# A change to a kernel

A Trainium2 kernel in raw Bass. Each change is traced through the code before it is run; then its result is given, and at the end why.

## The inputs

From the reference program:

~~~python
D_MODEL = 1024
BATCH = 1
SEQ = 1024
DEPTH = 1
ATT_HEADS = 8
ATT_HEAD_DIM = 64
ATT_WIDTH = ATT_HEADS * ATT_HEAD_DIM
Q_BLOCK = 128
FORGET_BIAS_CENTER = 2.0
GM_GROUPS = 4
GM_GROUP_DIM = 128
GM_WIDTH = GM_GROUPS * GM_GROUP_DIM
GM_CHUNK = 128
PEER_HEADS = 8
PEER_KEY_DIM = 256
PEER_HALF = PEER_KEY_DIM // 2
N_KEYS = 128
N_EXPERTS = N_KEYS * N_KEYS
PEER_TOPK = 16
PEER_TOK_BLOCK = 128
IN_COLS = 3 * ATT_WIDTH + ATT_HEADS + 2 * GM_WIDTH + 2 * D_MODEL
SPLIT_POINTS = (ATT_WIDTH, 2 * ATT_WIDTH, 3 * ATT_WIDTH, 3 * ATT_WIDTH + ATT_HEADS,
                3 * ATT_WIDTH + ATT_HEADS + 2 * GM_WIDTH,
                3 * ATT_WIDTH + ATT_HEADS + 2 * GM_WIDTH + D_MODEL)
EPS = 1e-6
kernel_name = "fox_gmlp_peer_adaln_hybrid"
_drawn_inputs = setup_inputs
def setup_inputs(seed: int = 0) -> dict:
    key = jax.random.key(seed)
    ks = jax.random.split(key, 20)
    nrm = jax.random.normal
    L, D = DEPTH, D_MODEL
    return {
        "x": nrm(ks[0], (BATCH, SEQ, D), jnp.float32),
        "c": nrm(ks[1], (BATCH, D), jnp.float32),
        "w_mod": nrm(ks[2], (L, D, 6 * D), jnp.float32) * (0.5 * D ** -0.5),
        "b_mod": nrm(ks[3], (L, 6 * D), jnp.float32) * 0.02,
        "norm1_g": 1.0 + 0.05 * nrm(ks[4], (L, D), jnp.float32),
        "w_in": nrm(ks[5], (L, D, IN_COLS), jnp.float32) * D ** -0.5,
        "b_forget": FORGET_BIAS_CENTER + 0.5 * nrm(ks[6], (L, ATT_HEADS), jnp.float32),
        "ln_v_g": 1.0 + 0.05 * nrm(ks[7], (L, GM_WIDTH), jnp.float32),
        "w_spatial": nrm(ks[8], (L, GM_GROUPS, GM_CHUNK, GM_CHUNK), jnp.float32) * GM_CHUNK ** -0.5,
        "b_spatial": 1.0 + 0.1 * nrm(ks[9], (L, GM_GROUPS, GM_CHUNK), jnp.float32),
        "w_branch_a": nrm(ks[10], (L, ATT_WIDTH, D), jnp.float32) * ATT_WIDTH ** -0.5,
        "w_branch_b": nrm(ks[11], (L, GM_WIDTH, D), jnp.float32) * GM_WIDTH ** -0.5,
        "w_out": nrm(ks[12], (L, D, D), jnp.float32) * D ** -0.5,
        "norm2_g": 1.0 + 0.05 * nrm(ks[13], (L, D), jnp.float32),
        "w_query": nrm(ks[14], (L, D, PEER_HEADS * PEER_KEY_DIM), jnp.float32) * D ** -0.5,
        "sub_keys": nrm(ks[15], (L, PEER_HEADS, 2, N_KEYS, PEER_HALF), jnp.float32) * PEER_HALF ** -0.5,
        "expert_u": nrm(ks[16], (L, N_EXPERTS, D), jnp.float32) * D ** -0.5,
        "expert_v": nrm(ks[17], (L, N_EXPERTS, D), jnp.float32) * PEER_HEADS ** -0.5,
        "final_g": 1.0 + 0.05 * nrm(ks[18], (D,), jnp.float32),
    }
def setup_inputs(seed=0):
    import zlib
    import numpy as np
    out = dict(_drawn_inputs(seed))
    spreads = {}
    factors = {'b_mod': 3.358,
     'norm1_g': 4.522,
     'b_forget': 2.716,
     'ln_v_g': 8.0,
     'b_spatial': 4.318,
     'norm2_g': 14.066}
    for name, (base, spread) in spreads.items():
        noise = np.random.default_rng([zlib.crc32(name.encode()), seed]).standard_normal(out[name].shape)
        drawn = base * np.exp(spread * noise) if base else spread * noise
        out[name] = __import__('jax').numpy.asarray(drawn.astype(out[name].dtype))
    for name, factor in factors.items():
        out[name] = (out[name] * factor).astype(out[name].dtype)
    return out
~~~

## The kernel

This version passes the check below. Parts that the changes do not touch are left out, as marked.

~~~python
from contextlib import ExitStack
import concourse.bass as bass
from concourse import mybir
F32 = mybir.dt.float32
F32R = mybir.dt.float32r
BF16 = mybir.dt.bfloat16
F16 = mybir.dt.float16
U32 = mybir.dt.uint32
ALU = mybir.AluOpType
ACT = mybir.ActivationFunctionType
AX = mybir.AxisListType
P = 128
D = 1024
SEQ = 1024
KD = D // P
TT = SEQ // P
HALF = 512
NH, DH = 8, 64
# ... lines 19 to 21 left out
PH, TOPK, NKEYS = 8, 16, 128
# ... lines 23 to 25 left out
CW = 256
# ... lines 27 to 30 left out
GATHERED = 3
DENSE = SEQ - GATHERED * P
# ... lines 33 to 37 left out
RETRIEVE = "retrieve"
KEEP = 16512
class Core:
    def __init__(self, nc, ctx):
        self.nc, self.ctx, self.kept = nc, ctx, KEEP
        self.early, self.early_sems = ExitStack(), []
        self.second, self.second_sems = ExitStack(), []
        self.psum = ctx.enter_context(nc.psum_tensor("psum", [P, 8, HALF], F32))
        self.bank = [self.psum[:, n, :] for n in range(8)]
    def sem(self, name, lasting=False):
        stack, sems = {False: (self.early, self.early_sems), RETRIEVE: (self.second, self.second_sems)}.get(lasting, (None, None))
        s = (stack or self.ctx).enter_context(self.nc.semaphore(name))
        if stack:
            sems.append(s)
        return s
    def sems(self, name, n, lasting=False):
        return [self.sem(f"{name}{k}", lasting) for k in range(n)]
# ... lines 55 to 57 left out
    def clear_second(self, pool):
        for s in self.second_sems:
            pool.sem_clear(s)
# ... lines 61 to 74 left out
    def at(self, name, kb, shape, dt=F32):
        return self.nc.alloc_sbuf_tensor_at(name, shape, dt, offset=BASE + int(kb * KB))
    def dram(self, name, shape, dt=F32):
        return self.nc.dram_tensor(name, shape, dt, kind="Internal").ap()
def times(eng, n, start=0):
# ... lines 80 to 85 left out
    def __init__(self, core, name, kb_hi, kb_lo, shape):
        self.hi = core.at(name + "_hi", kb_hi, shape, F32R)
        self.lo = core.at(name + "_lo", kb_lo, shape, F32R)
# ... lines 89 to 91 left out
    def __init__(self, core, tag, raw, hi, lo, cw=CW, free=4, lasting=False):
        self.FREE = free
        self.raw = [core.at(f"{tag}_raw{s}", raw[s], [P, KD, cw]) for s in range(2)]
        self.halves = [Halves(core, f"{tag}_w{s}", hi[s], lo[s], [P, KD, cw]) for s in range(2)]
        self.loaded = core.sems(f"{tag}_loaded", 2, lasting)
        self.hi_done = core.sems(f"{tag}_hi_done", 2, lasting)
        self.lo_done = core.sems(f"{tag}_lo_done", 2, lasting)
        self.products = core.sem(f"{tag}_products", lasting)
        self.evicted = core.sem(f"{tag}_evicted", lasting)
    def load(self, sp, s, i, parts, ahead=False):
        if not ahead:
            sp.wait_ge(self.hi_done[s], i + 1)
            sp.wait_ge(self.lo_done[s], i + 1)
        for k, src in parts:
            n = src.shape[0] // P
            sp.dma_start(self.raw[s][:, k:k + n, :], src.rearrange("(k p) n -> p k n", p=P)).then_inc(self.loaded[s], 16)
# ... lines 108 to 121 left out
    def channels_unit(self, nc, pe, bank, s, nb, x, half, unit, kbs=range(KD), xk=0):
# ... lines 123 to 133 left out
def split(nc, hi, lo, src):
    nc.vector.tensor_copy(hi, src)
    nc.vector.drain()
    return nc.vector.tensor_tensor(lo, src, hi.bitcast(F32), ALU.subtract)
# ... lines 138 to 146 left out
    def __init__(self, core, tag, xs, kb_xn, kb_squares, kb_tmp, kb_sums):
        self.xs, self.xn = xs, core.at(f"{tag}_xn", kb_xn, [P, TT, D])
        self.squares = core.at(f"{tag}_squares", kb_squares, [P, D])
        self.tmp = [core.at(f"{tag}_tmp{k}", kb_tmp + 2 * k, [P, HALF]) for k in range(4)]
        self.ss, self.root, self.rstd = (core.at(f"{tag}_s{k}", kb_sums + k / 8, [P, TT]) for k in range(3))
        self.ss_done, self.ms_done, self.root_done, self.xn_done, self.turned, self.affine, self.halved, self.saved = (
            core.sem(f"{tag}_{n}") for n in ("ss_done", "ms_done", "root_done", "xn_done", "turned", "affine", "halved", "saved"))
# ... lines 154 to 175 left out
        self.nc, self.core, self.t = nc, core, t
        self.x, self.w_a, self.w_b, self.w_out, self.x2_dram = x, w_a, w_b, w_out, x2_dram
        self.y, self.yb_hi, self.yb_lo, self.m, self.h2 = y, yb_hi, yb_lo, m, h2
        self.raw = [core.at(f"mg_raw{s}", 168 + 8 * s, [P, KD, CW]) for s in range(2)]
        self.halves = [Halves(core, f"mg_w{s}", 136 - 8 * s, 152 - 8 * s, [P, KD, CW]) for s in range(2)]
        places = ((136, 152), (128, 144), (0, 8), (16, 24))
        self.out_halves = [Halves(core, f"ro_w{c}", *places[c], [P, KD, CW]) for c in range(self.NC)]
        self.gate = [core.at(f"mg_gate{b}", 184 + 8 * b, [P, 2, SEQ]) for b in range(2)]
# ... lines 184 to 191 left out
        self.products, self.evicted = core.sem("mg_products"), core.sem("mg_evicted")
# ... lines 193 to 197 left out
        self.x2_done, self.squared, self.averaged, self.rooted, self.xn_done, self.turned, self.affine, self.halved = (
            core.sem(f"ro_{n}") for n in ("x2_done", "squared", "averaged", "rooted", "xn_done", "turned", "affine", "halved"))
# ... lines 200 to 372 left out
        def turn(tile):
            pe.wait_ge(self.xn_done, tile + 1)
            if tile >= 2:
                pe.wait_ge(self.affine, tile - 1)
            for k in range(KD):
                last = nc.tensor.transpose(self.core.bank[4 + 2 * (tile % 2) + k // 4][:, (k % 4) * P:(k % 4 + 1) * P],
                                           self.xn[tile % 2][:, k * P:(k + 1) * P], self.t.ident[:])
            last.then_inc(self.turned, 1)
# ... lines 381 to 402 left out
def front(nc, core, t, x, c_in, b_mod, norm1_g, norm2_g, ln_v_g, b_forget, norm, ring, ring_g, w_in, w_mod, w_spatial, b_spatial,
# ... lines 404 to 430 left out
    stored, qk_hi = core.sems("pj_stored", 4, True), core.sem("pj_qk_hi")
    ws_in, bs_in, wm_in = core.sem("gm_ws_in"), core.sem("gm_bs_in"), core.sems("gm_wm_in", 2)
    turned, var_done, root_done, wt_done, vn_done, mixed, read = (
        core.sem(f"gm_{n}") for n in ("turned", "var_done", "root_done", "wt_done", "vn_done", "mixed", "read"))
# ... lines 435 to 440 left out
    first = [sum(slot[3] for slot in slots[:n]) for n in range(len(slots) + 1)]
    at_slot = {kind: [n for n, slot in enumerate(slots) if slot[0] == kind][-1] for kind, _, _, _ in groups}
    GV, F, V, LAST = at_slot["gv"], at_slot["f"], at_slot["v"], len(slots) - 1
    TILES = 4 * D // CW
# ... lines 445 to 461 left out
    def place(u):
        return u // TT, u // TT % 2, TT - 1 - u % TT
# ... lines 464 to 473 left out
    with nc.Block() as block:
# ... lines 475 to 893 left out
        def _(act):
# ... lines 895 to 966 left out
            def exp(u):
# ... lines 968 to 971 left out
                nc.scalar.activation(prob[u % 4][:, 0:n], prob[u % 4][:, 0:n], ACT.Exp, bias=neg[:, u % 4:u % 4 + 1],
                                     scale=DH ** -0.5, accum_out=total[:, u % 4:u % 4 + 1]).then_inc(exped, 1)
# ... lines 974 to 1004 left out
        def _(pool):
# ... lines 1006 to 1008 left out
            nc.gpsimd.iota(t.iota16[:], pattern=[[1, TOPK]], base=0, channel_multiplier=0,
                           allow_small_or_imprecise_dtypes=True)
            pool.wait_ge(idsem, 3)
            nc.gpsimd.affine_select(out=t.ident[:], in_=t.ident[:], compare_op=ALU.not_equal, fill=1.0, base=0,
                                    pattern=[[-1, P]], channel_multiplier=1).then_inc(consts, 1)
            nc.gpsimd.affine_select(out=t.mask[:], in_=t.mask[:], compare_op=ALU.is_ge, fill=NEG, base=0,
                                    pattern=[[-1, P]], channel_multiplier=1).then_inc(consts, 1)
            nc.gpsimd.affine_select(out=t.tri[:], in_=t.tri[:], compare_op=ALU.is_ge, fill=0.0, base=0,
                                    pattern=[[1, P]], channel_multiplier=-1).then_inc(consts, 1)
            for use in range(2 * QK_USES):
# ... lines 1019 to 1021 left out
                pool.dma_start(t.qk_dram[0, rows_at, (j // 2) * HALF:(j // 2 + 1) * HALF], staged_r[use % 2][:].bitcast(F32)).then_inc(stored[use % 2], 16)
                pool.wait_ge(ring.evicted, first[QK + c] + j + 1 + ring.FREE)
                pool.dma_start(t.qk_dram[1, rows_at, (j // 2) * HALF:(j // 2 + 1) * HALF],
                               staged_r[2 + use % 2][:].bitcast(F32)).then_inc(stored[2 + use % 2], 16)
            for r in range(2 * GATE_SLOTS):
                pool.wait_ge(ring_g.evicted, r + 1 + ring_g.FREE)
                pool.dma_start(t.gate_dram[(r // 2) * P:(r // 2 + 1) * P, (r % 2) * HALF:(r % 2 + 1) * HALF],
# ... lines 1029 to 1035 stand in the diff
        self.u_rows = expert_u[0].rearrange("(i j) d -> j i d", j=NKEYS)
        self.dram = core.dram("ahead_dram", [self.BLOCKS, P, 2, HD])
        self.turn_bank, self.hide_bank = core.bank[0:2], core.bank[2:4]
        self.un_in, self.stored = core.sems("ah_un_in", 2, True), core.sems("ah_stored", 2, True)
        self.turned, self.hi_out, self.left, self.lo_out, self.hidden, self.gelued = (
            core.sem(f"ah_{n}", True) for n in ("turned", "hi_out", "left", "lo_out", "hidden", "gelued"))
    def place(self, tag, kb_un, kb_g):
        self.un = [self.core.at(f"ah_un_{tag}{m}", kb_un + 4 * m, [P, D]) for m in range(2)]
        self.g = [self.core.at(f"ah_g_{tag}{m}", kb_g + 1.25 * m, [P, HD]) for m in range(2)]
    def ut(self, hh, m, q):
        return hh[:, 4 * q:4 * q + 4, DENSE + m * P:DENSE + (m + 1) * P]
    def load(self, sp, n, m):
        sp.wait_ge(self.turned, n * 2 + 2)
        sp.dma_start(self.un[m][:], self.u_rows[:, bass.ds(n * 8 + 7, 1), :].rearrange("j a d -> j (a d)")).then_inc(self.un_in[m], 16)
    def store(self, sp, n, half):
        sp.wait_ge(self.gelued, n * 2 + (half + 3))
        sp.dma_start(self.dram[bass.ds(n, 1), :, half, :].rearrange("a e t -> e (a t)"), self.g[half][:]).then_inc(self.stored[half], 16)
    def turn(self, pe, n, m, pair):
# ... lines 1054 to 1061 left out
    def leave(self, pe, n, m):
        for q in range(2):
            pe.wait_ge(self.hi_out, n * 2 + (q + 1))
            self.nc.tensor.matmul(self.turn_bank[q].rearrange("p (k n) -> p k n", k=4), self.t.minus[:], self.ut(self.h.hi, m, q),
                                  start=False, stop=True, skip_group_check=True).then_inc(self.left, 1)
    def hide(self, pe, n, m, half):
        pe.wait_ge(self.lo_out, n * 2 + 4)
        pe.wait_ge(self.gelued, n * 2 + (half + 1))
        at, to = slice(DENSE + m * P, DENSE + (m + 1) * P), slice(half * HD, (half + 1) * HD)
        ops = [(a[:, k, at], b[:, k, to]) for a, b in ((self.h.lo, self.h.hi), (self.h.hi, self.h.lo), (self.h.hi, self.h.hi)) for k in range(KD)]
# ... lines 1072 to 1083 stand in the diff
                                      ACT.Copy).then_inc(self.lo_out, 1)
    def gelu(self, act, n, half, first=False):
        act.wait_ge(self.hidden, n * 2 + (half + 5))
        if not first:
            act.wait_ge(self.stored[half], n * 16)
        self.nc.scalar.activation(self.g[half][:], self.hide_bank[half][:, 0:HD], ACT.Gelu_apprx_tanh).then_inc(self.gelued, 1)
# ... lines 1090 to 1095 left out
def retrieve(nc, core, t, ring, sk, sk_in, w_query, h, pick_i, pick_j, gate, ahead, h_rows):
    sk_t = core.at("rt_sk_t", 80, [P, 2 * PH, NKEYS])
    q = [core.at(f"rt_q{s}", 128 + 8 * s, [P, 2, SEQ]) for s in range(2)]
    sc = [core.at(f"rt_sc{s}", 144 + 8 * s, [P, TT, 2, NKEYS]) for s in range(2)]
    rest = core.at("rt_rest", 160, [P, TT, 2, NKEYS])
    NSUM = TOPK + 7 * 8 + 8
# ... lines 1102 to 1105 left out
    best, place = core.at("rt_best", 199, [P, TT, TOPK]), core.at("rt_place", 199.5, [P, TT, TOPK], U32)
# ... lines 1107 to 1111 left out
    placed, apart, hot_done, picked = (core.sem(f"rt_{n}", lasting=RETRIEVE) for n in ("placed", "apart", "hot_done", "picked"))
# ... lines 1113 to 1116 left out
    JOBS = ahead.TAIL
    with nc.Block() as block:
        @block.sync
        def _(sp):
# ... lines 1121 to 1134 left out
        def _(pool):
# ... lines 1136 to 1155 left out
        def _(pe):
# ... lines 1157 to 1162 left out
            with pe.Fori(0, NPAIR) as i:
                for s in range(2):
                    ring.ready(pe, s, i)
                    for half in range(2):
# ... lines 1167 to 1169 left out
                        for m in range(2 * half, 2 * half + 2):
                            pe.wait_ge(sc_copied, i * 8 + (s * 4 + m + 1))
                            for k in range(4):
                                tt, p = 2 * m + k // 2, k % 2
# ... lines 1174 to 1198 left out
        def _(act):
# ... lines 1200 to 1243 left out
            exponentials(NPAIR - 2, 1)
            one_hot(NPAIR - 2, 1)
            chunk(NPAIR - 1, 1, last=True)
# ... lines 1247 to 1261 stand in the diff
            def top16(values, rest, top, top_i, then=None):
                for r in range(len(values)):
                    nc.vector.max(top[r][:, 0:8], values[r])
# ... lines 1265 to 1286 left out
            def combine(s):
# ... lines 1288 to 1295 left out
                left = rest[:].rearrange("p t q k -> p (t q k)")[:, 0:TT * NSUM].rearrange("p (t n) -> p t n", t=TT)
# ... lines 1297 to 1347 left out
            dve.sem_inc(ring.lo_done[0], 1)
# ... lines 1349 to 1351 left out
            locate(0)
            with dve.Fori(0, NPAIR - 1) as i:
                for s in range(2):
# ... lines 1355 to 1503 stand in the diff
    NKEPT = 4
    NU = 2 * (DENSE // P) - NKEPT
    PERIOD = 4
    PER = 4 * PERIOD - 2
# ... lines 1508 to 1515 stand in the diff
    ch = [Halves(core, f"ex_c{s}", 64 + 10 * s, 69 + 10 * s, [P, 2, DENSE]) for s in range(2)]
# ... lines 1517 to 1524 stand in the diff
    un_in, vn_in, w_in = core.sem("ex_un_in"), core.sem("ex_vn_in"), core.sems("ex_w_in", 2)
    u_row_in, v_row_in = core.sems("ex_u_row_in", 3), core.sems("ex_v_row_in", 3)
    turned, u_hi, u_lo, v_hi, v_lo, hidden, gelued, weighed, c_hi, c_lo, summed, added = (
        core.sem(f"ex_{n}") for n in ("turned", "u_hi", "u_lo", "v_hi", "v_lo", "hidden", "gelued", "weighed", "c_hi", "c_lo",
                                      "summed", "added"))
    row_used, dotted, dot_gelued, pre_in, cleared, indexed, carried = (
        core.sem(f"ex_{n}") for n in ("row_used", "dotted", "dot_gelued", "pre_in", "cleared", "indexed", "carried"))
    g_rows = g_row[:].rearrange("p n g -> p (n g)")
    def units(j):
        return 2 if j % PERIOD == PERIOD - 1 else 4
    def before(i, j, n):
        return i * PER + (j // PERIOD * PER + 4 * (j % PERIOD) + n)
    def rows_in(c, k):
        return c * 32 + 16 * (k // 3 + 1)
# ... lines 1539 to 1547 stand in the diff
        sp.wait_ge(v_lo, c + PRIME)
        sp.dma_start(vn[:], v_rows[:, bass.ds(c * 2, 2), :]).then_inc(vn_in, 16)
    def load_w(sp, c, s):
        sp.wait_ge(c_lo, c * 4 + (PRIME - 4))
        sp.dma_start(w[s][:].rearrange("p b n -> p (b n)"),
                     t.w_dram[bass.ds(c, 1)].rearrange("c j b n -> j (c b n)")).then_inc(w_in[s], 16)
# ... lines 1554 to 1557 left out
    HIDE_BANKS, TURN_BANKS, SHARE_BANKS, at = [], [], [], 0
# ... lines 1559 to 1570 left out
    assert at % 4 == 0
    LAST_SHARE_BANKS, at = {}, 0
    for j in range(PERIOD):
        at += (units(j + 1) if j < PERIOD - 1 else 0) + (units(j + 2) if j < PERIOD - 2 else 0)
        LAST_SHARE_BANKS[j] = [(at + n) % 4 for n in range(NU)]
        at += NU
# ... lines 1577 to 1587 stand in the diff
                load_w(sp, c + 2, j % 2)
                load_u(sp, i, j + 2)
                if j == 1:
                    load_pre(sp, i)
                load_v(sp, c + 1)
            with sp.Fori(0, NI) as i:
# ... lines 1594 to 1599 left out
        def _(pool):
# ... lines 1601 to 1603 left out
            def refill(c, s, slot, all_rows, to, col, done):
# ... lines 1605 to 1607 left out
                pool.sem_inc(carried, 1)
                gather(all_rows, to[col % 3], s, col, done[col % 3])
            def rows(c, s, last=False):
                for k in range(3):
                    refill(c, s, 2 * k + 1, u_all, u_row, 3 + k, u_row_in)
                    refill(c, s, 2 * k + 2, v_all, v_row, k, v_row_in)
                for k in range(3):
# ... lines 1615 to 1620 stand in the diff
                gather(u_all, u_row[k], 2, k, u_row_in[k])
            with pool.Fori(0, NSTEP // 2 - 1) as i:
# ... lines 1623 to 1626 left out
        @block.tensor
        def _(pe):
# ... lines 1629 to 1634 stand in the diff
                for k in range(4):
                    kb = (q % 2) * 4 + k
                    last = nc.tensor.transpose(core.bank[bank][:, k * P:(k + 1) * P], un[:, q // 2, kb * P:(kb + 1) * P], t.ident[:])
                last.then_inc(turned, 1)
            def hide(n, bank):
                e, half = n // 2, n % 2
                ops = [(ut(a, e, k), b[:, k, half * HD:(half + 1) * HD])
                       for a, b in ((h.lo, h.hi), (h.hi, h.lo), (h.hi, h.hi)) for k in range(KD)]
                for m, (lhsT, rhs) in enumerate(ops):
                    last = nc.tensor.matmul(core.bank[bank][:, 0:HD], lhsT, rhs, start=m == 0, stop=m == len(ops) - 1)
                last.then_inc(hidden, 1)
            def share(s, n, out, kept):
                tt, dh = n // 2, n % 2
# ... lines 1648 to 1663 left out
            def step(i, j, held, hiding=True, turning=True):
# ... lines 1665 to 1670 left out
                if hiding:
                    u_split(i, j + 1)
                    for n in range(units(j + 1)):
                        hide(n, take("hide", j + 1, n))
                pe.wait_ge(c_lo, i * (4 * PERIOD) + (4 * j + 4 + PRIME))
                pe.wait_ge(v_hi, i * PERIOD + (j + 1 + PRIME))
                pe.wait_ge(v_lo, i * PERIOD + (j + 1 + PRIME))
                for n in range(NU):
                    share(s, NKEPT + n, core.bank[take("share", j, n)], False)
                    if turning and n < units(j + 2):
# ... lines 1681 to 1686 stand in the diff
            for n in range(4):
                hide(n, n)
            for q in range(4):
                freed(0, ("hide", 0, q))
                turn(0, 1, q, q)
# ... lines 1692 to 1701 left out
        @block.scalar
        def _(act):
            act.sem_inc(u_hi, PRIME)
# ... lines 1705 to 1710 stand in the diff
                    nc.scalar.activation(ut(h.hi, q // 2, (q % 2) * 4, 4), core.bank[banks[q]].rearrange("p (k n) -> p k n", k=4),
                                         ACT.Copy).then_inc(u_hi, 1)
            def split_v(c):
                act.wait_ge(vn_in, c * 16 + 16)
                act.wait_ge(summed, c * NU + PRIME)
                nc.scalar.activation(vh.hi[:], vn[:], ACT.Copy).then_inc(v_hi, 1)
            def gelu(i, j, banks):
# ... lines 1718 to 1735 left out
            def step(i, j, turning=True, final=False):
# ... lines 1737 to 1748 left out
                if not final:
                    indices(c + 1, (j + 1) % 2, 2 * ROWS if turning or j < PERIOD - 2 else ROWS)
                if turning:
                    gelu(i, j + 2, HIDE_BANKS[(j + 1) % PERIOD])
# ... lines 1753 to 1758 stand in the diff
            gelu(0, 1, HIDE_BANKS[0])
            with act.Fori(0, NI) as i:
# ... lines 1761 to 1764 left out
        @block.vector
        def _(dve):
            dve.sem_inc(u_lo, PRIME)
            dve.sem_inc(v_lo, PRIME)
# ... lines 1769 to 1777 stand in the diff
                                        ut(h.hi, q // 2, (q % 2) * 4, 4).bitcast(F32), ALU.subtract).then_inc(u_lo, 1)
            def split_v(c):
                dve.wait_ge(v_hi, c + (1 + PRIME))
                nc.vector.tensor_tensor(vh.lo[:], vn[:], vh.hi[:].bitcast(F32), ALU.subtract).then_inc(v_lo, 1)
# ... lines 1782 to 1821 left out
            def add(i, j, turning=True):
# ... lines 1823 to 1840 left out
                    row_dot(c, 5)
                    row_add(c, 2)
# ... lines 1843 to 1848 stand in the diff
            split_v(0)
            weigh(0, 1, 0, dots=0)
            def step(i, j):
                c = i * PERIOD + j
                add(i, j)
# ... lines 1854 to 1868 left out
def finish(nc, core, t, final_g, acc, out):
# ... lines 1870 to 1874 left out
    scaled, summed, squared, averaged, rooted, normed, stored = (
        core.sem(f"fi_{n}") for n in ("scaled", "summed", "squared", "averaged", "rooted", "normed", "stored"))
    with nc.Block() as block:
        @block.sync
        def _(sp):
# ... lines 1880 to 1889 left out
        def _(pool):
            pool.wait_ge(g_in[0], 16)
            for c in range(3, TT, 2):
                nc.gpsimd.tensor_tensor(acc[:, c, :], acc[:, c, :], g2[:], ALU.mult).then_inc(scaled, 1)
        @block.vector
        def _(dve):
# ... lines 1896 to 1926 left out
        def _(act):
# ... lines 1928 to 1937 left out
def decoder_layer(nc, x, c, w_mod, b_mod, norm1_g, w_in, b_forget, ln_v_g, w_spatial, b_spatial, w_branch_a, w_branch_b,
          w_out, norm2_g, w_query, sub_keys, expert_u, expert_v, final_g, out):
    with ExitStack() as ctx:
        core = Core(nc, ctx)
        t = core
        t.ident, t.ident_bf = core.keep("ident", [P, P]), core.keep("ident_bf", [P, P], BF16)
# ... lines 1944 to 1965 left out
        h2 = Halves(core, "h2", 32, 96, [P, KD, SEQ])
# ... lines 1967 to 1979 left out
        pick_i, pick_j, gate = (core.at(f"pick{k}", 184 + 4 * k, [P, TT, P]) for k in range(3))
        ahead = Ahead(nc, core, t, expert_u, h2)
        ahead.place("rt", 24, 0)
# ... lines 1983 to 1996 stand in the diff
def kernel(**inputs):
    import numpy as np
# ... lines 1999 to 2010 left out
~~~

## The check

Each version is built for the chip and then run in the instruction-level simulator with its race detector on. The run must end, and the outputs must be finite and agree with the reference within bounds. A version can fail by a data race, a semaphore race, a deadlock, NaN or inf, wrong values, a read of memory that it has not written, or a refusal by the build. The simulator fills memory that was never written with NaN and refuses most reads of bytes that still belong to an earlier tile.

## Change 1, to the kernel above

~~~diff
--- before.py
+++ after.py
@@ -1029,7 +1029,7 @@
                                staged[r % 4][:]).then_inc(stored[r % 4], 16)
             middle.gpsimd(pool)
 class Ahead:
-    TAIL, EACH, END = 4, 2, 2
+    TAIL = 4
     BLOCKS = NKEYS // 8
     def __init__(self, nc, core, t, expert_u, h):
         self.nc, self.core, self.t, self.h = nc, core, t, h
@@ -1072,12 +1072,13 @@
         for i, (lhsT, rhs) in enumerate(ops):
             last = self.nc.tensor.matmul(self.hide_bank[half][:, 0:HD], lhsT, rhs, start=i == 0, stop=i == len(ops) - 1)
         last.then_inc(self.hidden, 1)
-    def split(self, act, n, m):
+    def upper(self, act, n, m):
         for q in range(2):
             act.wait_ge(self.turned, n * 2 + (q + 5))
             act.wait_ge(self.hidden, n * 2 + 2)
             self.nc.scalar.activation(self.ut(self.h.hi, m, q), self.turn_bank[q].rearrange("p (k n) -> p k n", k=4),
                                       ACT.Copy).then_inc(self.hi_out, 1)
+    def lower(self, act, n, m):
         for q in range(2):
             act.wait_ge(self.left, n * 2 + (q + 1))
             self.nc.scalar.activation(self.ut(self.h.lo, m, q), self.turn_bank[q].rearrange("p (k n) -> p k n", k=4),
@@ -1247,15 +1248,18 @@
             for n in range(2 * GATHERED):
                 act.wait_ge(h_turned, n + 1)
                 nc.scalar.activation(h_rows[:, n // 2, (n % 2) * HALF:(n % 2 + 1) * HALF], core.bank[4 + n % 4], ACT.Copy).then_inc(h_copied, 1)
-            ahead.split(act, 0, 0)
+            ahead.upper(act, 0, 0)
+            ahead.lower(act, 0, 0)
             exponentials(NPAIR - 1, 0)
-            ahead.split(act, 1, 1)
+            ahead.upper(act, 1, 1)
+            ahead.lower(act, 1, 1)
             one_hot(NPAIR - 1, 0)
             for n in range(JOBS):
                 for half in range(2):
                     ahead.gelu(act, n, half, first=n == 0)
                 if n + 2 < JOBS:
-                    ahead.split(act, n + 2, n % 2)
+                    ahead.upper(act, n + 2, n % 2)
+                    ahead.lower(act, n + 2, n % 2)
             exponentials(NPAIR - 1, 1)
         @block.vector
         def _(dve):
@@ -1355,149 +1359,145 @@
                     head(i * 2 + (s + 1), 1 - s)
             head(LAST, 1)
             conclude(LAST, 1, alone=True)
-def scatter(nc, core, t, pick_i, pick_j, gate, g_row, g_gate, ahead):
-    G, B = 16, t.WB
-    NG = B // G
-    JOB0, END0 = ahead.TAIL, ahead.TAIL + ahead.EACH * (DENSE // (2 * B))
-    assert END0 + ahead.END == ahead.BLOCKS
-    it, jt = core.at("sc_it", 168, [P, SEQ], F16), core.at("sc_jt", 170, [P, SEQ], F16)
-    gp = [core.at(f"sc_g{k}", 172 + 2 * k, [P, SEQ], F16) for k in range(2)]
+class Scatter:
+    G = 16
+    def __init__(self, nc, core, t, ahead):
+        self.nc, self.core, self.t, self.ahead = nc, core, t, ahead
+        G, B = self.G, t.WB
+        self.NG, self.GROUPS, self.TILES = B // G, DENSE // G, DENSE // B
+        self.JOBS = ahead.BLOCKS - ahead.TAIL
+        assert 3 * self.JOBS <= self.GROUPS
+        self.it, self.jt = core.at("sc_it", 172, [P, SEQ], F16), core.at("sc_jt", 174, [P, SEQ], F16)
+        self.gp = [core.at(f"sc_g{k}", 176 + 2 * k, [P, SEQ], F16) for k in range(2)]
+        self.iota = core.at("sc_iota", 196, [P, NKEYS, 2], F16)
+        places = [*range(140, 172, 4)]
+        self.hot_j = [core.at(f"sc_hj{s}", places.pop(), [P, G // 2, NKEYS, 2], F16) for s in range(2)]
+        self.hot_i, hot_g0, hot_g1 = ([core.at(f"sc_{n}{s}", places.pop(), [P, G // 2, NKEYS, 2], F16) for s in range(2)]
+                                      for n in ("hi", "hg", "hl"))
+        self.hot_g = [hot_g0, hot_g1]
+        self.w = [core.at(f"sc_w{s}", 64 * s, [P, NKEYS, B]) for s in range(2)]
+        self.copied, self.hot_dve, self.placed, self.evicted = (core.sem(f"sc_{n}") for n in ("copied", "hot_dve", "placed", "evicted"))
+        self.stored = core.sems("sc_stored", 2)
     GATE_SCALE = 2.0 ** 15
-    iota = core.at("sc_iota", 196, [P, NKEYS, 2], F16)
-    places = [*range(140, 164, 4), 176, 180]
-    hot_j = [core.at(f"sc_hj{s}", places.pop(), [P, G // 2, NKEYS, 2], F16) for s in range(2)]
-    hot_i, hot_g0, hot_g1 = ([core.at(f"sc_{n}{s}", places.pop(), [P, G // 2, NKEYS, 2], F16) for s in range(2)]
-                             for n in ("hi", "hg", "hl"))
-    hot_g = [hot_g0, hot_g1]
-    w = [core.at(f"sc_w{s}", 64 * s, [P, NKEYS, B]) for s in range(2)]
-    turned, copied, iota_done = (core.sem(f"sc_{n}") for n in ("turned", "copied", "iota_done"))
-    hot_dve, placed, evicted = (core.sem(f"sc_{n}") for n in ("hot_dve", "placed", "evicted"))
-    stored, w_free = core.sems("sc_stored", 2), core.sems("sc_w_free", 2)
-    with nc.Block() as block:
-        @block.gpsimd
-        def _(pool):
-            nc.gpsimd.iota(iota[:], pattern=[[1, NKEYS], [0, 2]], base=0, channel_multiplier=0,
-                           allow_small_or_imprecise_dtypes=True).then_inc(iota_done, 1)
-            pool.wait_ge(iota_done, 1)
-            core.clear_second(pool)
-        @block.tensor
-        def _(pe):
-            for a, src in enumerate((pick_i, pick_j, gate)):
-                for half in range(2):
-                    for k in range(4):
-                        last = nc.tensor.transpose(core.bank[2 * a + half][:, k * P:(k + 1) * P], src[:, half * 4 + k, :], t.ident[:])
-                last.then_inc(turned, 1)
-        @block.scalar
-        def _(act):
-            for a, dst in enumerate((it, jt)):
-                act.wait_ge(turned, a + 1)
-                nc.scalar.activation(dst[:], core.psum[:, 2 * a:2 * a + 2, :].rearrange("p b n -> p (b n)"), ACT.Copy)
-        @block.vector
-        def _(dve):
-            for g in range(GATHERED):
-                tile = TT - GATHERED + g
-                nc.vector.scalar_tensor_tensor(out=g_row[:, :, g], in0=pick_i[:, tile, :], scalar=float(NKEYS),
-                                               in1=pick_j[:, tile, :], op0=ALU.mult, op1=ALU.add)
-                nc.vector.tensor_copy(g_gate[:, :, g], gate[:, tile, :])
-            dve.wait_ge(turned, 3)
-            left = core.psum[:, 4:6, :].rearrange("p b n -> p (b n)")
-            nc.vector.tensor_scalar(gp[0][:], left, GATE_SCALE, None, ALU.mult)
+    def prepare(self, pick_i, pick_j, gate, g_row, g_gate):
+        nc, core, t = self.nc, self.core, self.t
+        turned, iota_done = core.sem("sc_turned"), core.sem("sc_iota_done")
+        with nc.Block() as block:
+            @block.gpsimd
+            def _(pool):
+                nc.gpsimd.iota(self.iota[:], pattern=[[1, NKEYS], [0, 2]], base=0, channel_multiplier=0,
+                               allow_small_or_imprecise_dtypes=True).then_inc(iota_done, 1)
+                pool.wait_ge(iota_done, 1)
+                core.clear_second(pool)
+            @block.tensor
+            def _(pe):
+                for a, src in enumerate((pick_i, pick_j, gate)):
+                    for half in range(2):
+                        for k in range(4):
+                            last = nc.tensor.transpose(core.bank[2 * a + half][:, k * P:(k + 1) * P], src[:, half * 4 + k, :], t.ident[:])
+                    last.then_inc(turned, 1)
+            @block.scalar
+            def _(act):
+                for a, dst in enumerate((self.it, self.jt)):
+                    act.wait_ge(turned, a + 1)
+                    nc.scalar.activation(dst[:], core.psum[:, 2 * a:2 * a + 2, :].rearrange("p b n -> p (b n)"), ACT.Copy)
+            @block.vector
+            def _(dve):
+                for g in range(GATHERED):
+                    tile = TT - GATHERED + g
+                    nc.vector.scalar_tensor_tensor(out=g_row[:, :, g], in0=pick_i[:, tile, :], scalar=float(NKEYS),
+                                                   in1=pick_j[:, tile, :], op0=ALU.mult, op1=ALU.add)
+                    nc.vector.tensor_copy(g_gate[:, :, g], gate[:, tile, :])
+                dve.wait_ge(turned, 3)
+                left = core.psum[:, 4:6, :].rearrange("p b n -> p (b n)")
+                nc.vector.tensor_scalar(self.gp[0][:], left, self.GATE_SCALE, None, ALU.mult)
+                dve.drain()
+                nc.vector.scalar_tensor_tensor(out=self.gp[1][:], in0=left, scalar=self.GATE_SCALE, in1=self.gp[0][:],
+                                               op0=ALU.mult, op1=ALU.subtract)
+    def job(self, k):
+        n = self.ahead.TAIL + k
+        return n, n % 2
+    def pairs(self, v, g):
+        return v[:, g * self.G:(g + 1) * self.G].rearrange("p (a b) -> p a b", b=2).unsqueeze(2).to_broadcast(
+            [P, self.G // 2, NKEYS, 2])
+    def vector(self, dve):
+        nc = self.nc
+        keys = self.iota[:].unsqueeze(1).to_broadcast([P, self.G // 2, NKEYS, 2])
+        for g in range(self.GROUPS):
+            s = g % 2
+            if g >= 2:
+                dve.wait_ge(self.placed, g - 1)
+            nc.vector.tensor_tensor(self.hot_j[s][:], keys, self.pairs(self.jt, g), ALU.is_equal)
+            nc.vector.tensor_tensor(self.hot_i[s][:], keys, self.pairs(self.it, g), ALU.is_equal)
             dve.drain()
-            nc.vector.scalar_tensor_tensor(out=gp[1][:], in0=left, scalar=GATE_SCALE, in1=gp[0][:],
-                                           op0=ALU.mult, op1=ALU.subtract)
-    with nc.Block() as block:
-        def pairs(v, i, g):
-            return v[:, bass.ds(i * 2 * B + g * G, G)].rearrange("p (a b) -> p a b", b=2).unsqueeze(2).to_broadcast(
-                [P, G // 2, NKEYS, 2])
-        keys = iota[:].unsqueeze(1).to_broadcast([P, G // 2, NKEYS, 2])
-        @block.vector
-        def _(dve):
-            with dve.Fori(0, DENSE // (2 * B)) as i:
-                for g in range(2 * NG):
-                    dve.wait_ge(placed, i * 2 * NG + (g + 1))
-                    nc.vector.tensor_tensor(hot_j[g % 2][:], keys, pairs(jt, i, g), ALU.is_equal)
-                    nc.vector.tensor_tensor(hot_i[g % 2][:], keys, pairs(it, i, g), ALU.is_equal)
-                    dve.drain()
-                    nc.vector.tensor_tensor(hot_g[0][g % 2][:], hot_j[g % 2][:], pairs(gp[0], i, g), ALU.mult)
-                    nc.vector.tensor_tensor(hot_g[1][g % 2][:], hot_j[g % 2][:], pairs(gp[1], i, g),
-                                            ALU.mult).then_inc(hot_dve, 1)
-        @block.tensor
-        def _(pe):
-            pe.sem_inc(placed, 2)
-            with pe.Fori(0, DENSE // (2 * B)) as i:
-                for g in range(2 * NG):
-                    pe.wait_ge(hot_dve, i * 2 * NG + (g + 1))
-                    for q in range(G // 4):
-                        pe.wait_ge(evicted, i * 2 * NG * 4 + (g * 4 + q + 1))
-                        for tt in range(4):
-                            pair, one = (q * 4 + tt) // 2, tt % 2
-                            for k in range(2):
-                                last = nc.tensor.matmul(core.bank[4 + q][:, tt * P:(tt + 1) * P],
-                                                        hot_g[1 - k][g % 2][:, pair, :, one], hot_i[g % 2][:, pair, :, one],
-                                                        start=k == 0, stop=k == 1)
-                        last.then_inc(copied, 1)
-                    last = pe.drain().then_inc(placed, 1)
-                    n, m = i * 2 + (JOB0 + g // 4), g // 4
-                    if g % 4 == 0:
-                        ahead.turn(pe, n, m, i + JOB0 // 2)
-                    elif g % 4 == 1:
-                        ahead.leave(pe, n, m)
-                    else:
-                        ahead.hide(pe, n, m, g % 4 - 2)
-            ahead.turn(pe, END0, 0, END0 // 2)
-            ahead.leave(pe, END0, 0)
-            for half in range(2):
-                if half == 0:
-                    ahead.turn(pe, END0 + 1, 1, END0 // 2)
+            nc.vector.tensor_tensor(self.hot_g[0][s][:], self.hot_j[s][:], self.pairs(self.gp[0], g), ALU.mult)
+            nc.vector.tensor_tensor(self.hot_g[1][s][:], self.hot_j[s][:], self.pairs(self.gp[1], g), ALU.mult).then_inc(self.hot_dve, 1)
+    def tensor(self, pe):
+        nc, ahead = self.nc, self.ahead
+        n, m = self.job(0)
+        ahead.turn(pe, n, m, n // 2)
+        ahead.leave(pe, n, m)
+        for g in range(self.GROUPS):
+            pe.wait_ge(self.hot_dve, g + 1)
+            for q in range(self.G // 4):
+                if g >= 1:
+                    pe.wait_ge(self.evicted, 4 * (g - 1) + q + 1)
+                for tt in range(4):
+                    pair, one = (q * 4 + tt) // 2, tt % 2
+                    for k in range(2):
+                        last = nc.tensor.matmul(self.core.bank[4 + q][:, tt * P:(tt + 1) * P],
+                                                self.hot_g[1 - k][g % 2][:, pair, :, one], self.hot_i[g % 2][:, pair, :, one],
+                                                start=k == 0, stop=k == 1)
+                last.then_inc(self.copied, 1)
+            pe.drain().then_inc(self.placed, 1)
+            k = g // 3
+            if k < self.JOBS and g % 3 < 2:
+                ahead.hide(pe, *self.job(k), g % 3)
+            if k + 1 < self.JOBS and g % 3 >= 1:
+                n, m = self.job(k + 1)
+                if g % 3 == 1:
+                    ahead.turn(pe, n, m, n // 2)
                 else:
-                    ahead.leave(pe, END0 + 1, 1)
-                ahead.hide(pe, END0, 0, half)
-            for half in range(2):
-                ahead.hide(pe, END0 + 1, 1, half)
-        @block.scalar
-        def _(act):
-            act.sem_inc(evicted, 4)
-            with act.Fori(0, DENSE // (2 * B)) as i:
-                for g in range(2 * NG):
-                    s = g // NG
-                    if g % NG == 0:
-                        act.wait_ge(w_free[s], i + 1)
-                    for q in range(G // 4):
-                        act.wait_ge(copied, i * 2 * NG * 4 + (g * 4 + q + 1))
-                        b0 = (g % NG) * G + q * 4
-                        nc.scalar.activation(w[s][:, :, b0:b0 + 4], core.bank[4 + q].rearrange(
-                            "p (t j) -> p j t", t=4), ACT.Copy,
-                                             scale=1.0 / GATE_SCALE).then_inc(evicted, 1)
-                    n, m = i * 2 + (JOB0 + g // 4), g // 4
-                    if g % 4 == 1:
-                        ahead.split(act, n, m)
-                    elif g % 4 >= 2:
-                        ahead.gelu(act, n, g % 4 - 2)
-            ahead.split(act, END0, 0)
-            ahead.split(act, END0 + 1, 1)
-            for n in range(END0, END0 + 2):
-                for half in range(2):
-                    ahead.gelu(act, n, half)
-        @block.sync
-        def _(sp):
-            for s in range(2):
-                sp.sem_inc(w_free[s], 1)
-            for m in range(2):
-                ahead.load(sp, JOB0 + m, m)
-            with sp.Fori(0, DENSE // (2 * B)) as i:
-                for s in range(2):
-                    ahead.load(sp, i * 2 + (JOB0 + 2 + s), s)
-                    for half in range(2):
-                        ahead.store(sp, i * 2 + (JOB0 + s), half)
-                    sp.wait_ge(evicted, i * 2 * NG * 4 + ((s + 1) * NG * 4 + 4))
-                    sp.dma_start(t.w_dram[:, :, bass.ds(i * 2 + s, 1), :].rearrange("c j b n -> j c (b n)"),
-                                 w[s][:].rearrange("p (c e) t -> p c (e t)", e=2)).then_inc(stored[s], 16)
-                    sp.wait_ge(stored[s], (i + 1) * 16)
-                    sp.sem_inc(w_free[s], 1)
-            for n in range(END0, END0 + 2):
-                for half in range(2):
-                    ahead.store(sp, n, half)
-def experts(nc, core, t, expert_u, expert_v, h, h_rows, acc, g_row, g_gate, ahead):
+                    ahead.leave(pe, n, m)
+    def scalar(self, act):
+        ahead = self.ahead
+        ahead.upper(act, *self.job(0))
+        ahead.lower(act, *self.job(0))
+        for g in range(self.GROUPS):
+            tile = g // self.NG
+            s = tile % 2
+            if g % self.NG == 0 and tile >= 2:
+                act.wait_ge(self.stored[s], tile // 2 * 16)
+            for q in range(self.G // 4):
+                act.wait_ge(self.copied, 4 * g + q + 1)
+                b0 = (g % self.NG) * self.G + q * 4
+                self.nc.scalar.activation(self.w[s][:, :, b0:b0 + 4], self.core.bank[4 + q].rearrange("p (t j) -> p j t", t=4), ACT.Copy,
+                                          scale=1.0 / self.GATE_SCALE).then_inc(self.evicted, 1)
+            k = g // 3
+            if k < self.JOBS and g % 3 < 2:
+                ahead.gelu(act, self.job(k)[0], g % 3)
+            if k + 1 < self.JOBS and g % 3 >= 1:
+                (ahead.upper if g % 3 == 1 else ahead.lower)(act, *self.job(k + 1))
+    def sync(self, sp, next_u):
+        ahead = self.ahead
+        for k in range(3):
+            ahead.load(sp, *self.job(k))
+        for g in range(self.GROUPS):
+            tile, k = g // self.NG, g // 3
+            if k < self.JOBS and g % 3 < 2:
+                ahead.store(sp, self.job(k)[0], g % 3)
+            if k + 3 < self.JOBS and g % 3 == 1:
+                ahead.load(sp, *self.job(k + 3))
+            if g == self.GROUPS - self.NG:
+                next_u(sp)
+            if g % self.NG == self.NG - 1:
+                sp.wait_ge(self.evicted, 4 * (g + 1))
+                sp.dma_start(self.t.w_dram[:, :, tile:tile + 1, :].rearrange("c j b n -> j c (b n)"),
+                             self.w[tile % 2][:].rearrange("p (c e) t -> p c (e t)", e=2)).then_inc(self.stored[tile % 2], 16)
+    def stored_all(self, eng):
+        for s in range(2):
+            eng.wait_ge(self.stored[s], self.TILES // 2 * 16)
+def experts(nc, core, t, expert_u, expert_v, h, h_rows, acc, g_row, g_gate, ahead, scatter):
     PRIME = 24
     NSTEP = NKEYS // 2
     NB = DENSE // t.WB
@@ -1508,8 +1508,8 @@
     LAGGING = PERIOD - 2
     ROWS = 2 * GATHERED
     SLOTS = 2 * ROWS
-    un = core.at("ex_un", 164, [P, 2, D])
-    vn = core.at("ex_vn", 188, [P, 2, D])
+    un = core.at("ex_un", 188, [P, 2, D])
+    vn = core.at("ex_vn", 164, [P, 2, D])
     vh = Halves(core, "ex_v", 172, 180, [P, 2, D])
     w = [core.at(f"ex_w{s}", 84 + 5 * s, [P, NB, 2 * t.WB]) for s in range(2)]
     act_out = [core.at(f"ex_g{s}", 196 + 1.25 * s, [P, HD]) for s in range(2)]
@@ -1517,8 +1517,8 @@
     pre = core.at("ex_pre", 0, [P, 2, HD])
     u_row = [core.at(f"ex_u_row{k}", 140 + 4 * k, [P, D]) for k in range(3)]
     v_row = [core.at(f"ex_v_row{k}", 152 + 4 * k, [P, D]) for k in range(3)]
-    row = [core.at(f"ex_row{s}", 94 + s / 16, [P, 2 * ROWS], U32) for s in range(3)]
-    dot, act_dot, coef = (core.at(f"ex_{n}", 94.25 + k / 16, [P, ROWS]) for k, n in enumerate(("dot", "act_dot", "coef")))
+    row = [core.at(f"ex_row{s}", 199.5 + s / 16, [P, 2 * ROWS], U32) for s in range(3)]
+    dot, act_dot, coef = (core.at(f"ex_{n}", 199.6875 + k / 16, [P, ROWS]) for k, n in enumerate(("dot", "act_dot", "coef")))
     u_rows = expert_u[0].rearrange("(i j) d -> j i d", j=NKEYS)
     v_rows = expert_v[0].rearrange("(i j) d -> j i d", j=NKEYS)
     gates = g_gate[:].rearrange("p n g -> p (n g)")
@@ -1539,9 +1539,10 @@
     def ut(hh, e, k, n=1):
         at = slice(DENSE + e * P, DENSE + (e + 1) * P)
         return hh[:, k, at] if n == 1 else hh[:, k:k + n, at]
-    def load_u(sp, i, j):
+    def load_u(sp, i, j, first=False):
         c, n = i * PERIOD + j, units(j) // 2
-        sp.wait_ge(turned, before(i, j, PRIME))
+        if not first:
+            sp.wait_ge(turned, before(i, j, PRIME))
         sp.dma_start(un[:, 0:n, :], u_rows[:, bass.ds(c * 2, n), :]).then_inc(un_in, 16)
     def load_v(sp, c):
         sp.wait_ge(v_hi, c + PRIME)
@@ -1577,11 +1578,13 @@
     with nc.Block() as block:
         @block.sync
         def _(sp):
+            scatter.sync(sp, lambda sp: load_u(sp, 0, 0, True))
+            load_u(sp, 0, 1)
+            sp.wait_ge(scatter.placed, scatter.GROUPS)
+            load_v(sp, 0)
+            scatter.stored_all(sp)
             load_w(sp, 0, 0)
-            load_u(sp, 0, 0)
             load_w(sp, 1, 1)
-            load_u(sp, 0, 1)
-            load_v(sp, 0)
             for half in range(2):
                 sp.wait_ge(ahead.stored[half], ahead.BLOCKS * 16)
             def step(i, j, c):
@@ -1615,6 +1618,7 @@
                     if not last:
                         refill(c, s, 2 * k + 7, u_all, u_row, ROWS + k, u_row_in)
                     refill(c, s, 2 * k + 8, v_all, v_row, 3 + k, v_row_in)
+            pool.wait_ge(scatter.placed, scatter.GROUPS)
             pool.wait_ge(indexed, 1)
             pool.sem_inc(carried, 1)
             for k in range(3):
@@ -1629,6 +1633,7 @@
             pe.sem_inc(turned, PRIME)
             pe.sem_inc(hidden, PRIME)
             pe.sem_inc(summed, PRIME)
+            scatter.tensor(pe)
             def turn(i, j, q, bank):
                 if q == 0:
                     pe.wait_ge(un_in, i * (PERIOD * 16) + (j * 16 + 16))
@@ -1681,6 +1686,8 @@
                         turn(i, j + 2, n, take("turn", j + 2, n))
                     if n < NKEPT:
                         share(s, n, core.bank[4 + n], True)
+            pe.wait_ge(ahead.lo_out, 2 * ahead.BLOCKS + 2)
+            pe.wait_ge(ahead.gelued, 2 * ahead.BLOCKS + 2)
             for q in range(4):
                 turn(0, 0, q, q)
             u_split(0, 0)
@@ -1705,6 +1712,7 @@
             act.sem_inc(v_hi, PRIME)
             act.sem_inc(gelued, PRIME)
             act.sem_inc(c_hi, PRIME)
+            scatter.scalar(act)
             def split_u(i, j, banks, quads=None):
                 for q in quads or range(units(j)):
                     act.wait_ge(turned, before(i, j, q + 1 + PRIME))
@@ -1753,6 +1761,9 @@
             indices(0, 2)
             indices(0, 0)
             split_u(0, 0, range(4))
+            for half in range(2):
+                act.wait_ge(ahead.stored[half], ahead.BLOCKS * 16)
+            scatter.stored_all(act)
             gelu(0, 0, range(4))
             split_u(0, 1, range(4))
             split_v(0)
@@ -1769,9 +1780,9 @@
             dve.sem_inc(c_lo, PRIME)
             dve.sem_inc(added, PRIME)
             dve.sem_inc(weighed, PRIME)
+            scatter.vector(dve)
+            dve.wait_ge(scatter.evicted, 4 * scatter.GROUPS)
             nc.vector.memset(core.psum[:, 4:8, :].rearrange("p b n -> p (b n)"), 0.0).then_inc(cleared, 1)
-            nc.vector.memset(acc[:, NKEPT // 2:TT, :].rearrange("p t d -> p (t d)"), 0.0)
-            dve.drain()
             def split_u(i, j, q, bank):
                 dve.wait_ge(u_hi, before(i, j, q + 1 + PRIME))
                 nc.vector.tensor_tensor(ut(h.lo, q // 2, (q % 2) * 4, 4), core.bank[bank].rearrange("p (k n) -> p k n", k=4),
@@ -1843,6 +1854,9 @@
                 dve.drain()
             for q in range(4):
                 split_u(0, 0, q, q)
+            dve.wait_ge(scatter.stored[0], scatter.TILES // 2 * 16)
+            nc.vector.memset(acc[:, NKEPT // 2:TT, :].rearrange("p t d -> p (t d)"), 0.0)
+            dve.drain()
             weigh(0, 0, 0)
             for q in range(4):
                 split_u(0, 1, q, q)
@@ -1983,14 +1997,15 @@
         h_rows = core.at("h_rows", 128, [P, GATHERED, D])
         retrieve(nc, core, t, ring_q, sk, sk_in, w_query, h2, pick_i, pick_j, gate, ahead, h_rows)
         core.end_early()
-        ahead.place("sc", 184, 192)
+        ahead.place("sc", 180, 197)
         t.WB = 64
         t.w_dram = core.dram("w_dram", [NKEYS // 2, P, DENSE // t.WB, 2 * t.WB])
         g_row, g_gate = core.at("g_row", 200, [P, P, GATHERED]), core.at("g_gate", 201.5, [P, P, GATHERED])
-        scatter(nc, core, t, pick_i, pick_j, gate, g_row, g_gate, ahead)
+        scatter = Scatter(nc, core, t, ahead)
+        scatter.prepare(pick_i, pick_j, gate, g_row, g_gate)
         core.end_second()
         acc = core.at("acc", 0, [P, TT, D])
-        experts(nc, core, t, expert_u, expert_v, h2, h_rows, acc, g_row, g_gate, ahead)
+        experts(nc, core, t, expert_u, expert_v, h2, h_rows, acc, g_row, g_gate, ahead, scatter)
         finish(nc, core, t, final_g, acc, out)
 _INS = ["x", "c", "w_mod", "b_mod", "norm1_g", "w_in", "b_forget", "ln_v_g", "w_spatial", "b_spatial", "w_branch_a",
         "w_branch_b", "w_out", "norm2_g", "w_query", "sub_keys", "expert_u", "expert_v", "final_g"]
~~~

### Trace

1. The hunks in order.
- `Ahead` loses `EACH, END`; `split` becomes `upper` (banks to `h.hi`, `hi_out`) and `lower` (banks to `h.lo`, `lo_out`); `retrieve` calls the two in sequence.
- `scatter` becomes `Scatter`: `prepare` keeps its own block, while `vector`, `tensor`, `scalar` and `sync` are unrolled over 40 groups. New places for `it`, `jt`, `gp` and the two `hot_j` tiles; `w_free` and the primes go.
- `experts`: `un` and `vn` swap 164/188; `row`, `dot`, `act_dot`, `coef` move to 199.5 and up.
- `load_u` gains `first`; SP, PE, ACT and DVE run the scatter part first and Pool waits for its `placed`, with new waits.
- The `acc` memset moves later; `ahead.place("sc", 180, 197)`.

2. `upper` and `lower`. The two loops and their waits are those of `split`, and `retrieve` runs them back to back. Nothing changes there.

3. Layout in KiB during the scatter part. `w` is 128·64·4 B = 32 KiB: 0–32 and 64–96. `h2` is 32–64 and 96–128, `h_rows` 128–140. Eight hot tiles of 4 KiB: 140–172. `it` 172–174, `jt` 174–176, `gp` 176–180, ahead's `un` 180–188, expert `un` 188–196, `iota` 196–196.5, ahead's `g` 197–199.5 (HD = 320, 1.25 KiB each), `row` 199.5–199.6875, three sums to 199.875, `g_row` from 200. All are disjoint. `pick_i` 184–188, `pick_j` and `gate` to 196 are read in `prepare`, a separate block; ahead's loads into 180–188 begin in the next block.

4. Ahead counts. Waits such as `gelued, n*2+(half+3)` and `lo_out, n*2+4` imply bases of 2 for those, and 4 for `turned` and `hidden`. Jobs 0–3 are retrieve's, and `job(0)` gives n=4, m=0. SP loads n=4 (turned 10), n=5 (turned 12), both met by 4+8=12. The load n=6 waits 14, that is, job 4 turned; PE turns job 4 before any group, needing only the first load. At g=1 the load n=7 waits 16, given by PE's turn of job 5 at g=1. Middle, g=16: k=5, hide n=9 half 1, turn n=10; the SP load n=12 waits 26 = 4+2·11, job 10 turned. Last: k=11, g=33 and 34 hide n=15; its turn is at g=31 and leave at g=32. 12 jobs use 36 groups at most, under 40.

5. Can the split stages deadlock or overwrite? PE at g=1: hide half 1, turn next. ACT at g=1: evict, gelu half 1, `upper(job 1)`, which waits turned and `hidden` 2·5+2=12 = 4+2·4, jobs 0–3 hidden, so the slot's older occupant is finished. At g=2 PE `leave` waits `hi_out`, already behind ACT's g=1 work; ACT `lower` waits `left`. At g=3 hide waits `lo_out` 14. Each wait points at earlier work, so no cycle. The turn banks are free when job k+1 turns, because `hide(k)` already waited for `lo_out` of job k. Between turn and leave PE writes only group banks 4–7.

6. Groups. DVE at g=2 waits `placed` 1, at g=39 waits 38: the hot slot's reader g−2 has drained. PE bank 4+q at g waits `evicted` 4(g−1)+q+1, the eviction of that bank in the group before; g=0 follows a block boundary. The two matmuls on a 128-column slice run consecutively, and `start` on a later slice clears bits only, not data, as the Trainium skill's PSUM page states. `placed` rides on a drain, a completion signal by that page. The dependent DVE products follow a drain, and the first product precedes the second on the DVE queue, where the Vector page describes a held start until the pipe empties.

7. `w` reuse. Tile t's store waits `evicted` 4(g+1): 16 at t=0, 160 at t=9. ACT at tile 2 waits `stored[0]` 16, at tile 8 waits 64, at tile 9 `stored[1]` 64. Each semaphore thus has one store in flight and ends at 80, which `stored_all` names. The full increment is the landing signal by the DMA page. SP's g loop waits only for ACT and PE work of the same or earlier g, while ACT looks two tiles back; no cycle.

8. Could expert `un` be loaded too soon? `next_u` at g=36 writes 188–196, idle since `prepare`. The missing `turned` wait protected nothing at the first load. `load_u(0,1)` waits `before(0,1,24)` = 28, base 24 plus four turns of (0,0), so the shared `un_in` has only one DMA outstanding.

9. Is PE's start on banks 0–3 safe? It waits `lo_out` 34 = 2+32 and `gelued` 34 = 2+32: banks 0–1 and 2–3 have been read. The `h` slots rewritten by both `split_u` functions wait for turns issued after every ahead hide; matmuls complete in program order by the TensorE page. This closes.

10. Overlays after the scatter part.
- `u_row`, `v_row` 140–164: Pool waits `placed` 40 before the first gather.
- `vn` 164–172: SP waits `placed` 40. That implies `hot_dve` 40, so DVE has finished with the hot tiles, `it`, `jt` and `gp`.
- `vh.hi` 172–180: ACT waits `vn_in`, which follows that. `vh.lo` 180–188: DVE waits `v_hi`; PE's last read of ahead's `un` was at g=31, drained.
- ex `w` 84–94 and `w_dram` reads: SP runs `stored_all` first.
- `act_out` 196–198.5: ACT waits both `ahead.stored` at 256 before `gelu(0, 0, ...)`; `iota` was last read before `hot_dve` 40, and ACT has passed `copied` 160.

11. Suspicion: DVE waits only `stored[0]`, yet `ch` 64–84 lies on `w[1]`. The memset touches `acc` tiles 2–7, 8–32 KiB, over `w[0]` alone, and `stored[0]` 80 covers it. The weighing needs `act_out` and the loaded weights; ACT's gelu and SP's `load_w` both come after `stored_all`. Its body is left out, but its inputs carry that order. `pre` at 0–2.5 is loaded by SP after `stored_all` and `ahead.stored`.

12. PSUM clear: DVE waits `evicted` 160 = 4·40, all evictions, before clearing banks 4–7; PE's group matmuls are behind those. The moved `acc` memset still has its drain before `weigh(0, 0, 0)`.

13. Start-up cycle? SP at `load_u(0,1)` needs PE's turn, which needs ahead's final gelu, `lo_out` and the already issued `un`. ACT's new waits before `gelu(0,0)` need stores that SP issued before that point. Pool's wait needs PE's groups, which need nothing from Pool. `indices` is left out; its order relative to Pool's `indexed`/`carried` lines is unchanged. No cycle appears.

14. Semaphores and names. `Scatter`'s semaphores are created after `end_early`, by the same default call as the old ones; two fewer are needed. `clear_second` stays in `prepare`, before `end_second`. Primes for the expert semaphores precede the scatter calls on each visible engine. Slices became static with the same shapes; store views keep 64 by 128 elements per partition. Operands remain SBUF/PSUM for ACT, PE and DVE; Pool touches no PSUM.

15. Weighing: no fault remains. The riskiest new access is weighing into `ch` over `w[1]`, closed by `scatter.stored_all(act)` before `gelu(0, 0, range(4))` and by `scatter.stored_all(sp)` before `load_w`. The left-out bodies of `weigh` and `indices` are the residual doubt. The forecast is a pass.

Verdict before the run: it passes the check (chance of passing: 83 in 100).

### Result

The version passed the check. It also gave the right result on a Trainium2 chip.

## Why change 1 passed

A near version deadlocked:

~~~text
DeadlockException: Deadlock detected!
simulate(): machine quiescent with 7 timeline(s) still parked — deadlock:
  Core 0: PE waits for SP, SP waits for PE.
  The program has branches, so an instruction said to be still to come may never run.
  Core 0: PE is stuck at I-11674 (EventSemaphore, just before kernel.py:1059): ah_un_in0 (Sem226) is 48 and must be >= 64. SP I-10794 (DMACopy, kernel.py:1049) would add 16, but SP is stuck at it; 3 more instructions would add to it.
[cut]
~~~

From that version to this one:

~~~diff
--- before.py
+++ after.py
@@ -1481,5 +1481,5 @@
     def sync(self, sp, next_u):
         ahead = self.ahead
-        for k in range(2):
+        for k in range(3):
             ahead.load(sp, *self.job(k))
         for g in range(self.GROUPS):
~~~

The near version broke at the hand-off of `ahead`'s row buffers between SP and PE. In `Scatter.sync`, `for k in range(3):` loads jobs 0, 1 and 2 (n = 4, 5, 6). Inside the group loop `ahead.load(sp, *self.job(k + 3))` starts at job 3, so the prologue must supply three jobs. The third load waits for `turned` 14, reached when PE turns n=4 before any group. It therefore needs nothing later.

The near version had `range(2)`, so n=6 was never loaded. `ah_un_in0` then held 48: n=0 and n=2 from `retrieve`, plus n=4. At g=4 PE, about to turn n=6, needs 64; the message shows exactly 48 against 64. SP's next load into that slot is n=8, which waits for `turned` 18 = 4 + 2·7, the turn of n=6. PE waits for SP and SP for PE. The message's "3 more instructions" fit n=10, 12 and 14.

The rule is in the code: the prologue must load exactly the items below the loop's first look-ahead index, here 3. The wait inside `turn` is left out; the message supplies its value. The passing version also gave the right result on the chip.

The trace in hindsight. Step 4 decided it: it listed the loads of n=4, 5 and 6, and recounted `turned` as 10, 12, 14 and 16. It checked that counter, but not the `ah_un_in0` total of 64 that n=6 must reach.

Step 6 is false in part: "the Vector page describes a held start until the pipe empties". That page holds an instruction for a changed start quadrant or a pointer-scalar mismatch; both products start in the same quadrant and use no pointer scalar, so the second is not held.

Steps 11 and 13 rested partly on the left-out bodies of `weigh` and `indices`, step 4 on that of `turn`. The pass settles those doubts for the simulator; the chip run gave the right result.

To carry over. When a loop is unrolled with a prefetch distance, check that the prologue issues exactly the items below the loop's first look-ahead index, and compare the consumer's per-slot semaphore total for the first item past the prologue.
